# A change to a kernel

A Trainium2 kernel in raw Bass. Each change is traced through the code before it is run; then its result is given, and at the end why.

## The inputs

From the reference program:

~~~python
D_MODEL = 1024
BATCH = 1
SEQ = 128
DEPTH = 2
DEC_BATCH = 1
DEC_SEQ = 1024
PAST_LEN = 128
GRID_W = 64
MLA_HEADS = 6
MLA_Q_RANK = 384
MLA_KV_RANK = 256
MLA_NOPE_DIM = 64
MLA_ROPE_DIM = 32
MLA_V_DIM = 64
MLA_QK_DIM = MLA_NOPE_DIM + MLA_ROPE_DIM
MLA_WIDTH = MLA_HEADS * MLA_V_DIM
FNET_GROUPS = 4
FNET_GROUP_DIM = 64
FNET_WIDTH = FNET_GROUPS * FNET_GROUP_DIM
GQA_HEADS = 6
GQA_KV_HEADS = 2
GQA_HEAD_DIM = 64
GQA_GROUP = GQA_HEADS // GQA_KV_HEADS
GQA_WIDTH = GQA_HEADS * GQA_HEAD_DIM
MIX_WIDTH = MLA_WIDTH + FNET_WIDTH + GQA_WIDTH
IN_SIZES = (MLA_Q_RANK, MLA_KV_RANK, MLA_ROPE_DIM, FNET_WIDTH,
            GQA_WIDTH, GQA_KV_HEADS * GQA_HEAD_DIM, GQA_KV_HEADS * GQA_HEAD_DIM)
IN_WIDTH = sum(IN_SIZES)
D_FF = -(-8 * D_MODEL // (3 * 256)) * 256
ROPE_THETA = 10000.0
EPS = 1e-6
Q_BLOCK = 128
kernel_name = "hybrid_mla_fnet_gqa_diffusion_step"
~~~

The reference program's inputs, by name, type and shape:

~~~text
x_prompt: float32 [1, 128, 1024]
x_sample: float32 [1, 1024, 1024]
cache_mla_ckv: float32 [1, 2, 128, 256]
cache_mla_krope: float32 [1, 2, 128, 32]
cache_gqa_k: float32 [1, 2, 128, 2, 64]
cache_gqa_v: float32 [1, 2, 128, 2, 64]
c: float32 [1, 1024]
c_ctx: float32 [1024]
w_ada: float32 [2, 1024, 6144]
b_ada: float32 [2, 6144]
g_norm1: float32 [2, 1024]
g_norm2: float32 [2, 1024]
w_in: float32 [2, 1024, 1568]
g_q_a: float32 [2, 384]
w_q_up: float32 [2, 384, 576]
g_kv_a: float32 [2, 256]
w_kv_up: float32 [2, 256, 768]
g_q_head: float32 [2, 64]
g_k_head: float32 [2, 64]
w_out: float32 [2, 1024, 1024]
w_ffn_gate: float32 [2, 1024, 2816]
w_ffn_up: float32 [2, 1024, 2816]
w_ffn_down: float32 [2, 2816, 1024]
g_final: float32 [1024]
~~~

## The kernel

This version passes the check below. Parts that the changes do not touch are left out, as marked.

~~~python
from contextlib import ExitStack
import numpy as np
import concourse.bass as bass
from concourse import mybir
F32 = mybir.dt.float32
F32R = mybir.dt.float32r
ALU = mybir.AluOpType
ACT = mybir.ActivationFunctionType
AX_X = mybir.AxisListType.X
P = 128
D_MODEL, DEPTH, EPS = 1024, 2, 1e-6
CTX, LAT, PAST = 128, 1024, 128
T = CTX + LAT
KEYS = CTX + PAST + LAT
KT = KEYS // P
DK = D_MODEL // P
G, GW = 3, T // 3
NOPE, ROPE, VD, HEADS = 64, 32, 64, 6
# ... lines 19 to 36 left out
RING, STAGES = 6, 3
# ... lines 38 to 70 left out
    total, after = [0] * slots, []
# ... lines 72 to 80 left out
TILES, GROUPS = 18, 10
LAST_OF_GROUP = [9 * h + e for h in range(2) for e in (1, 3, 5, 7, 8)]
PAIRS = HEADS
PREP_AT = (3, 5, 7)
# ... lines 85 to 88 left out
def chunk_no(s, c=0):
    if s < 0:
        return chunk_no(s + TILES, c) - PAIR_CHUNKS
# ... lines 92 to 94 left out
def chunks_through(s):
    return chunk_no(s) + len(chunks_of(s))
PAIR_CHUNKS = 50
def products_at(s, first, last):
    if s - 4 in LAST_OF_GROUP:
        return LAST_OF_GROUP.index(s - 4)
    if not first and s + TILES - 4 in LAST_OF_GROUP:
        return LAST_OF_GROUP.index(s + TILES - 4) - GROUPS
# ... lines 103 to 112 stand in the diff
    ctx = ExitStack()
    with ctx:
# ... lines 115 to 119 left out
        at = [0]
        def place(name, shape, dt, offset):
            return nc.alloc_sbuf_tensor_at(name, shape, dt, offset=base + offset)
        def keep(name, shape, dt=F32):
            size = int(np.prod(shape[1:])) * 4
            size += -size % 32
            at[0] += size
            return place(name, shape, dt, at[0] - size)
        x = keep("x", [P, DK, T])
# ... lines 129 to 138 stand in the diff
        probs = place("probs", [P, 2, T], F32, rs_at)
        act_lo = place("act_lo", [P, 2, T], F32R, rs_at)
        ident = keep("ident", [P, P])
        ones = keep("ones", [P, P])
        head_ones = keep("head_ones", [P, P])
        mod = keep("mod", [P, DEPTH * 48, 2])
        vecs = keep("vecs", [P, 80])
        lmod = keep("lmod", [P, 48, 2])
        b_ada_t = keep("b_ada_t", [P, 96])
        lvec = keep("lvec", [P, 32])
        gs = keep("gs", [P, 2, DK, 2])
        silu_c = keep("silu_c", [P, 2, DK])
# ... lines 151 to 159 left out
        def phase(first, *tensors):
            got, off = [], ph + first
            for name, shape, dt in tensors:
                got.append(place(name, shape, dt, off))
                off += int(np.prod(shape[1:])) * 4
            assert off <= room, (tensors[-1][0], off - room)
            return got
# ... lines 167 to 169 left out
        EVB = EV_SLOTS * GW * 4
        ev_q, u_raw, u_hi, u_lo, a_hi, a_lo, r_raw, r_out = phase(
            0, ("ev_q", [P, EV_SLOTS, GW], F32), ("u_raw", [P, 2, T], F32), ("u_hi", [P, 2, T], F32R),
            ("u_lo", [P, 2, T], F32R), ("a_hi", [P, 9, 512], F32R), ("a_lo", [P, 9, 512], F32R),
            ("r_raw", [P, 2, 4, GW], F32), ("r_out", [P, RO_SLOTS, GW], F32))
        cache_t = place("cache_t", [P, 2, P], F32, rs_at + 3 * GW * 4)
        cq_raw, cq_hi, cq_lo, ckv_hi, ckv_lo, nat_out = phase(
            EVB, ("cq_raw", [P, 3, T], F32), ("cq_hi", [P, 3, T], F32R), ("cq_lo", [P, 3, T], F32R),
            ("ckv_hi", [P, 2, KEYS], F32R), ("ckv_lo", [P, 2, KEYS], F32R), ("nat_out", [P, 416], F32))
        cache_in, ctx_in = phase(EVB, ("cache_in", [P, 416], F32), ("ctx_in", [P, 4, P], F32))
        qst, vst, mq_hi, mq_lo, mk_hi, mk_lo, mv, gq2, gk2, gk_lo, gv2, pt_hi, pt_lo, o_both = phase(
            0, ("qst", [P, T], F32), ("vst", [P, KT, VD], F32), ("mq_hi", [P, T], F32R), ("mq_lo", [P, T], F32R),
            ("mk_hi", [P, KEYS], F32R), ("mk_lo", [P, KEYS], F32R), ("mv", [P, KT, P], F32R),
            ("gq2", [P, T], F32R), ("gk2", [P, KEYS], F32R), ("gk_lo", [P, KEYS], F32R), ("gv2", [P, KT, P], F32R),
# ... lines 184 to 192 stand in the diff
            return nc.dram_tensor(name, shape, F32, kind="Internal").ap()
        s_in = dram("s_in", (SCR_ROWS, T))
# ... lines 195 to 198 left out
        s_kn = dram("s_kn", (HEADS, NOPE, KEYS))
        s_kr = dram("s_kr", (ROPE, KEYS))
        s_gq = dram("s_gq", (HEADS, VD, T))
        s_gk = dram("s_gk", (2, VD, KEYS))
        s_v = dram("s_v", (KEYS, 8, VD))
        s_cc = dram("s_cc", (KVR, CTX))
        s_mix = dram("s_mix", (16, 64, T))
        def sem(name):
            return ctx.enter_context(nc.semaphore(name))
        unit_loaded = [sem(f"unit_loaded{i}") for i in range(STAGES)]
# ... lines 209 to 228 left out
        q_loaded, k_loaded, v_loaded = sem("q_loaded"), sem("k_loaded"), sem("v_loaded")
        prep_hi, prep_q, prep_k, prep_v = sem("prep_hi"), sem("prep_q"), sem("prep_k"), sem("prep_v")
# ... lines 231 to 237 stand in the diff
        gate_mm, up_mm, silu_done, act_f, act_h, act_done = (
            sem("gate_mm"), sem("up_mm"), sem("silu_done"), sem("act_f"), sem("act_h"), sem("act_done"))
        down_mm, down_add = sem("down_mm"), sem("down_add")
        pre_loaded, pre_const, pre_ident, pre_tr, pre_vec, pre_silu, pre_tab = (
            sem("pre_loaded"), sem("pre_const"), sem("pre_ident"), sem("pre_tr"), sem("pre_vec"), sem("pre_silu"),
            sem("pre_tab"))
# ... lines 244 to 250 stand in the diff
        w_in_v = a["w_in"].rearrange("l (k p) n -> l p k n", p=P)
        w_q_up_v = a["w_q_up"].rearrange("l (k p) (h n) -> l k p h n", p=P, h=HEADS)
        w_kv_up_v = a["w_kv_up"].rearrange("l (k p) (h c n) -> l k c p h n", p=P, h=HEADS, c=2)
        w_out_v = a["w_out"].rearrange("l (k p) n -> l p k n", p=P)
# ... lines 255 to 261 stand in the diff
            return slice(g * GW, (g + 1) * GW)
        def key_pieces(g):
            if g == 0:
                return [(0, CTX, 0), (CTX, GW, CTX + PAST)]
            return [(0, GW, g * GW + PAST)]
        def halves(g):
            return [(0, 0, CTX), (1, CTX, GW)] if g == 0 else [(1, g * GW, (g + 1) * GW)]
# ... lines 269 to 287 left out
        def settle(eng):
            eng.sem_inc(settled[eng], 1)
        @block.sync
        def _(sp):
            n = 0
            for src, r0, rn in (("c_ctx", 0, 8), ("c", 8, 8)):
                v = a[src] if src == "c_ctx" else a[src].rearrange("a d -> (a d)")
                sp.dma_start(vec_rows[r0:r0 + rn, :], v.rearrange("(k p) -> k p", p=P)).then_inc(pre_loaded, 16)
            sp.dma_start(vec_rows[16:32, :], a["g_norm1"].rearrange("l (k p) -> (l k) p", p=P)).then_inc(pre_loaded, 16)
            sp.dma_start(vec_rows[32:48, :], a["g_norm2"].rearrange("l (k p) -> (l k) p", p=P)).then_inc(pre_loaded, 16)
            sp.dma_start(vec_rows[48:56, :], a["g_final"].rearrange("(k p) -> k p", p=P)).then_inc(pre_loaded, 16)
            sp.dma_start(vec_rows[56:62, :], a["g_q_a"].rearrange("l (k p) -> (l k) p", p=P)).then_inc(pre_loaded, 16)
            sp.dma_start(vec_rows[62:66, :], a["g_kv_a"].rearrange("l (k p) -> (l k) p", p=P)).then_inc(pre_loaded, 16)
            for j, name in enumerate(("g_q_head", "g_k_head")):
                r0 = 66 + 2 * j
                sp.dma_start(vec_rows[r0:r0 + 2, 0:64], a[name]).then_inc(pre_loaded, 16)
                sp.dma_start(vec_rows[r0:r0 + 2, 64:128], a[name]).then_inc(pre_loaded, 16)
                for q in range(4):
                    sp.dma_start(vec_rows[r0 + 4:r0 + 6, 32 * q:32 * q + 32],
                                 a[name][:, 32 * (1 - q % 2):32 * (1 - q % 2) + 32]).then_inc(pre_loaded, 16)
            sp.dma_start(ada_rows[:, :], a["b_ada"].rearrange("l (k p) -> (l k) p", p=P)).then_inc(pre_loaded, 16)
            sp.dma_start(tab_in[:, 0:256], a["t_chan"]).then_inc(pre_loaded, 16)
            sp.dma_start(tab_in[:, 256:512], a["t_ctx"]).then_inc(pre_loaded, 16)
            for i in range(9):
                if i >= 2:
# ... lines 313 to 320 stand in the diff
                    sp.wait_ge(unit_split, l * UNITS + u + 1)
                    settle(sp)
                    dst = w_in_st[:, s, c0:c1 or unit_width(u)]
                    if dst_shape:
                        dst = dst.rearrange("p (k n) -> p k n", n=dst_shape)
                    sp.dma_start(dst, src).then_inc(unit_loaded[s], 16)
                def wait_ev_stored(jobs):
# ... lines 328 to 330 left out
                    for s, v in sorted(need.items()):
                        sp.wait_ge(ev_stored[s], l * EV_TOTAL[s] + v)
                        settle(sp)
# ... lines 334 to 340 left out
                def load_r(r):
# ... lines 342 to 346 left out
                    def get(dst, src):
                        sp.dma_start(dst, src).then_inc(r_loaded[s], 16)
# ... lines 349 to 390 left out
                for k in range(N_QUP):
                    load_unit(U_QUP + k, w_q_up_v[l, k, :, :, 0:NOPE], NOPE, 0, HEADS * NOPE)
                    sp.dma_start(w_in_st[:, (U_QUP + k) % STAGES, HEADS * NOPE:HEADS * (NOPE + ROPE)]
                                 .rearrange("p (h n) -> p h n", n=ROPE), w_q_up_v[l, k, :, :, NOPE:])\
                        .then_inc(unit_loaded[(U_QUP + k) % STAGES], 16)
# ... lines 396 to 398 left out
                for k in range(N_KVUP):
                    load_unit(U_KVUP + k, w_kv_up_v[l, k, 0], NOPE, 0, HEADS * NOPE)
                    sp.dma_start(w_in_st[:, (U_KVUP + k) % STAGES, HEADS * NOPE:HEADS * (NOPE + VD)]
                                 .rearrange("p (h n) -> p h n", n=VD), w_kv_up_v[l, k, 1])\
                        .then_inc(unit_loaded[(U_KVUP + k) % STAGES], 16)
# ... lines 404 to 454 left out
                def store_o(p, pi, g):
                    sp.wait_ge(o_done, pi * GROUPS + g + 1)
# ... lines 457 to 496 stand in the diff
                        sp.wait_ge(mix_split, l * G * DK + i - 3)
                    sp.dma_start(wk[:, i % 4, :], mix_v[k * P:(k + 1) * P, cols(g)]).then_inc(mix_loaded[i % 4], 16)
                for m in range(STAGES, N_OUT):
                    load_unit(U_OUT + m, w_out_v[l, :, :, m * P:(m + 1) * P], P)
                with sp.Fori(0, CHUNKS) as c:
                    for j in range(6):
                        s = (U_FFN + j) % STAGES
                        sp.wait_ge(unit_split, l * UNITS + c * 6 + U_FFN + j + 1)
                        if j < 4:
                            src = (w_gate_v, w_up_v)[j % 2][l, c, j // 2]
                            dst = w_in_st[:, s, :].rearrange("p (k n) -> p k n", n=P)
                        else:
                            src = w_down_v[l, c, j - 4]
                            dst = w_in_st[:, s, :].rearrange("p (k n) -> p k n", n=512)
                        sp.dma_start(dst, src).then_inc(unit_loaded[s], 16)
            for i in range(9):
                sp.wait_ge(y_ev_act, i + 1)
                sp.wait_ge(y_ev_dve, i + 1)
                dst = o["y_prompt"][0] if i == 0 else o["y_sample"][0, (i - 1) * P:i * P, :]
                sp.dma_start(dst, y_out[:, i % 2, :]).then_inc(y_stored[i % 2], 16)
            sp.wait_ge(y_stored[0], 5 * 16)
            sp.wait_ge(y_stored[1], 4 * 16)
            for s in range(EV_SLOTS):
                sp.wait_ge(ev_stored[s], DEPTH * EV_TOTAL[s])
            sp.wait_ge(nat_stored, DEPTH * 48)
        @block.gpsimd
        def _(pool):
            pool.memset(ident[:, :], 0.0).then_inc(pre_ident, 1)
# ... lines 525 to 527 left out
            with pool.Fori(0, DEPTH) as l:
# ... lines 529 to 539 left out
                def split_unit(u):
                    s, st, w = u % RING, u % STAGES, unit_width(u)
                    pool.wait_ge(unit_loaded[st], l * (STAGE_LOADS[st] * 16) + loads_through(u) * 16)
                    wait_slot_used(u - RING)
# ... lines 544 to 592 left out
                def pair(p, last=False):
                    pi = l * PAIRS + p
                    steps = [low_steps(False, pi * 2 + 1), () if last else low_steps(True, pi * 2 + 2)]
                    for s in range(TILES):
                        pool.wait_ge(inv_done, pi * TILES + s + 1)
                        settle(pool)
                        n = P if is_ctx(s) else T
                        pool.tensor_scalar(probs[:, s % 2, 0:n], probs[:, s % 2, 0:n], exp_inv[:, s:s + 1], 1.0,
                                           ALU.mult, ALU.mult).then_inc(p_done, 1)
# ... lines 602 to 609 stand in the diff
                    pair(p)
# ... lines 611 to 616 stand in the diff
                for u in range(U_FFN + 4, U_FFN + 6):
                    split_unit(u)
                with pool.Fori(1, CHUNKS) as c:
                    for j in range(6):
                        s, st = j, j % STAGES
                        n = l * UNITS + c * 6 + U_FFN + j
                        pool.wait_ge(unit_loaded[st], l * (STAGE_LOADS[st] * 16) + c * (6 // STAGES * 16)
# ... lines 624 to 628 left out
                        settle(pool)
# ... lines 630 to 633 left out
            for i in range(G * DK):
                g, k = divmod(i, DK)
                pool.wait_ge(sq_used, (2 * DEPTH + 1) * G * DK + 4)
                pool.wait_ge(stat_rs, DEPTH * STATS + g + 1)
# ... lines 638 to 641 left out
        def _(act):
# ... lines 643 to 672 left out
            with act.Fori(0, DEPTH) as l:
                act.wait_ge(lay_ready, l + 1)
                norm_x(l * STATS, l * (2 * G * DK), 0)
                def store_ev(e, ev):
                    act.wait_ge(ev_done, l * EVJ + e + 1)
                    s = e % EV_SLOTS
                    def put(dst, src):
                        act.dma_start(dst, src).then_inc(ev_stored[s], 16)
# ... lines 681 to 703 left out
                    elif e < E_QUP:
                        j = e - E_DFT - 1
                        r0, c0 = 384 + P * (j // 4), CTX + 256 * (j % 4)
# ... lines 707 to 743 left out
                def r_store(r):
                    kind, t, g = R_JOBS[r]
                    for n, (r_, i, k) in enumerate(R_USES):
# ... lines 747 to 750 left out
                        def put(dst, src):
                            act.dma_start(dst, src).then_inc(r_stored[s], 16)
# ... lines 753 to 798 left out
                def exp_tile(pi, s):
                    act.wait_ge(max_done, pi * TILES + s + 1)
                    if s >= 2:
                        act.wait_ge(t_mm, pi * PAIR_CHUNKS + chunks_through(s - 2))
                    n = P if is_ctx(s) else T
                    nc.scalar.activation(probs[:, s % 2, 0:n], s_place(s)[:, 0:n], ACT.Exp,
                                         bias=neg_max[:, s % TILES:s % TILES + 1],
                                         accum_out=exp_sum[:, s % TILES:s % TILES + 1]).then_inc(exp_done, 1)
                def pair(p, first=False, last=False):
# ... lines 808 to 811 left out
                    for s in steps_of(last):
                        r = s - 2
                        if r < TILES:
                            b, q0 = group_of(r) % 2, P * ((r % 9) % 2)
                            for c, k0, n in chunks_of(r):
                                bank, col = t_place(r, c)
                                act.wait_ge(t_mm, pi * PAIR_CHUNKS + chunk_no(r, c) + 1)
                                if c == 0 and q0 == 0 and (group_of(r) >= 2 or not first):
                                    act.wait_ge(pv_mm, pi * GROUPS + group_of(r) - 1)
# ... lines 821 to 829 left out
                def out_both(pi, s, first, last):
                    g = products_at(s, first, last)
                    if g is not None:
                        n = CTX if g % 5 == 4 else 256
                        act.wait_ge(pv_mm, pi * GROUPS + g + 1)
                        act.wait_ge(o_done, pi * GROUPS + g)
                        nc.scalar.activation(o_both[0:64, 0, 0:n], ps[0:64, 7, 0:n], ACT.Copy)
                        nc.scalar.activation(o_both[0:64, 1, 0:n], ps[64:P, 7, 0:n], ACT.Copy).then_inc(both_done, 1)
# ... lines 838 to 843 left out
                with act.Fori(0, CHUNKS) as c:
                    for j in range(6):
# ... lines 846 to 849 left out
                        nc.scalar.activation(wk[:, j % 2, :], ps[:, 2 * g, 0:GW], ACT.Silu).then_inc(silu_done, 1)
            act.wait_ge(down_add, DEPTH * CHUNKS * G * DK + 6)
            norm_x(DEPTH * STATS, DEPTH * 2 * G * DK, None)
            for i in range(G * DK):
                g, k = divmod(i, DK)
                act.wait_ge(nx_mul, DEPTH * 2 * G * DK + i + 1)
# ... lines 856 to 863 left out
        def _(dve):
            nc.vector.memset(ones[:, :], 1.0).then_inc(unit_split, STAGES)
# ... lines 866 to 874 left out
            nc.vector.tensor_copy(b_ada_t[:, :], ps[:, 4, 128:224]).then_inc(pre_vec, 1)
            nc.vector.tensor_copy(chan_hi[:, :], tab_in[:, 0:256]).then_inc(pre_tab, 1)
            nc.vector.tensor_copy(cseq_hi[:, :, :], tab_in[:, 256:512].rearrange("p (c t) -> p c t", c=2))\
                .then_inc(pre_tab, 1)
            dve.wait_ge(pre_tab, 2)
            nc.vector.tensor_tensor(chan_lo[:, :], tab_in[:, 0:256], chan_hi[:, :].bitcast(F32), ALU.subtract)\
                .then_inc(pre_tab, 1)
            nc.vector.tensor_tensor(cseq_lo[:, :, :], tab_in[:, 256:512].rearrange("p (c t) -> p c t", c=2),
                                    cseq_hi[:, :, :].bitcast(F32), ALU.subtract).then_inc(pre_tab, 1)
            for i in range(9):
                dve.wait_ge(x_tr, 2 * i + 2)
# ... lines 886 to 899 stand in the diff
                dve.wait_ge(stat_y0, stat + 1)
                nc.vector.scalar_tensor_tensor(out=nt[:, 2, :], in0=nt[:, 1, :], scalar=-0.5, in1=nt[:, 1, :],
# ... lines 902 to 905 left out
                nc.vector.scalar_tensor_tensor(out=rs[:, slot, :], in0=nt[:, 2, :], scalar=1.5, in1=nt[:, 1, :],
                                               op0=ALU.add, op1=ALU.mult).then_inc(stat_rs, 1)
            def split_norm(n0):
                for i in range(G * DK):
                    g, k = divmod(i, DK)
# ... lines 911 to 915 left out
            with dve.Fori(0, DEPTH) as l:
                steps = [0]
                def link(ins):
                    steps[0] += 1
# ... lines 920 to 926 stand in the diff
                nc.vector.tensor_copy(lvec[:, 5:9], vecs[:, 66:74].rearrange("p (v l) -> p l v", l=DEPTH)[:, l])
                nc.vector.tensor_copy(lvec[:, 9:17], vecs[:, 16:32].rearrange("p (l k) -> p l k", l=DEPTH)[:, l])
                link(nc.vector.tensor_copy(lvec[:, 17:25],
                                           vecs[:, 32:48].rearrange("p (l k) -> p l k", l=DEPTH)[:, l]))
                q_gains = lvec[:, 5:9].rearrange("p (a b) -> p a b", b=2)[:, :, 0]
                nc.vector.tensor_scalar(q_gains, q_gains, GQA_SCALE, None, ALU.mult)
                def gain_and_scale(which):
                    for c in range(2):
                        ins = nc.vector.scalar_tensor_tensor(
                            out=gs[:, which, :, c], in0=lmod[:, 24 * which + 8:24 * which + 16, c], scalar=1.0,
                            in1=lvec[:, 9 + 8 * which:17 + 8 * which], op0=ALU.add, op1=ALU.mult)
# ... lines 938 to 942 left out
                def dft_high(i):
# ... lines 944 to 950 left out
                    nc.vector.tensor_copy(w_hi[:, u % RING, :], w_in_st[:, st, :]).then_inc(dft_hi, 1)
# ... lines 952 to 1042 left out
                for i, (c0, w) in enumerate(((0, P), (P, P), (256, ROPE), (288, P))):
# ... lines 1044 to 1046 left out
                    nc.vector.tensor_copy(nat_out[:, c0:c0 + w], ps[:, 6 + i % 2, 0:w]).then_inc(tr_ev, 1)
                def inverse(pi, s):
                    dve.wait_ge(exp_done, pi * TILES + s + 1)
                    i = s % TILES
                    nc.vector.reciprocal(exp_inv[:, i:i + 1], exp_sum[:, i:i + 1]).then_inc(inv_done, 1)
                def high_steps(mla, tiles_done, groups_done, y):
# ... lines 1053 to 1061 left out
                    def v_high():
                        dve.wait_ge(v_loaded, (y + 1) * 16)
                        dve.wait_ge(pv_mm, groups_done)
                        nc.vector.tensor_copy(v2[:, :, 0:VD], vst[:, :, :]).then_inc(prep_hi, 1)
                    return q_high, k_high, v_high
                for step in high_steps(True, l * PAIRS * TILES, l * PAIRS * GROUPS, l * 12):
                    step()
                def max_tile(pi, s):
                    dve.wait_ge(s_mm, pi * TILES + s + 1)
                    n = P if is_ctx(s) else T
                    nc.vector.tensor_reduce(neg_max[:, s % TILES:s % TILES + 1], s_place(s)[:, 0:n], AX_X, ALU.max,
                                            negate=True).then_inc(max_done, 1)
                def out_sum(pi, s, first, last):
                    g = products_at(s, first, last)
# ... lines 1076 to 1090 stand in the diff
                             () if last else high_steps(True, pi * TILES + 9, pi * GROUPS + 5, pi * 2 + 2)]
                    if first:
# ... lines 1093 to 1096 left out
                    for s in steps_of(last):
                        r = s - 2
                        if s < TILES and s % 9 + 1 in PREP_AT and steps[s // 9]:
                            steps[s // 9][PREP_AT.index(s % 9 + 1)]()
                        if s < TILES or not last:
                            max_tile(pi, s)
                        if s <= TILES or not last:
                            inverse(pi, s - 1)
                        if r < TILES:
                            b, q0 = group_of(r) % 2, P * ((r % 9) % 2)
                            for c, k0, n in chunks_of(r):
                                bank, col = t_place(r, c)
                                dve.wait_ge(pt_hi_done, pi * PAIR_CHUNKS + chunk_no(r, c) + 1)
                                nc.vector.tensor_tensor(
                                    pt_lo[:, b, k0:k0 + n, q0:q0 + P],
                                    ps[:, bank, col:col + n * P].rearrange("p (k t) -> p k t", t=P),
# ... lines 1113 to 1136 stand in the diff
                for i in range(G * DK):
                    g, k = divmod(i, DK)
# ... lines 1139 to 1143 left out
                def add_gated(m, g, gate, bank, done):
                    for c, c0, c1 in halves(g):
                        ins = nc.vector.scalar_tensor_tensor(
                            out=x[:, m, c0:c1], in0=ps[:, bank, c0 - g * GW:c1 - g * GW],
                            scalar=lmod[:, gate + m, c:c + 1], in1=x[:, m, c0:c1], op0=ALU.mult, op1=ALU.add)
# ... lines 1149 to 1183 left out
        def _(pe):
# ... lines 1185 to 1191 left out
            nc.tensor.transpose(ps[:, 4, 0:74], vec_rows[0:74, :], ident[0:74, 0:74])
            nc.tensor.transpose(ps[:, 4, 128:224], ada_rows[:, :], ident[0:96, 0:96]).then_inc(pre_tr, 1)
            for i in range(9):
                pe.wait_ge(x_loaded[i % 2], (i // 2 + 1) * 16)
                for half in range(2):
                    pe.wait_ge((x_ev_act, x_ev_dve)[half], i)
                    for j in range(4):
                        k = 4 * half + j
                        ins = nc.tensor.transpose(ps[:, half, j * P:(j + 1) * P], x_in[:, i % 2, k * P:(k + 1) * P],
# ... lines 1201 to 1215 stand in the diff
                    pe.wait_ge(sq_done, n0 + i + 1)
                    nc.tensor.matmul(ps[:, 5 + g, 0:GW], ones[:, :], wk[:, i % 4, :], start=(k == 0),
                                     stop=(k == DK - 1)).then_inc(sq_used, 1)
            with pe.Fori(0, DEPTH) as l:
                def unit(u, n):
                    pe.wait_ge(unit_split, l * UNITS + u + 1 + STAGES)
# ... lines 1222 to 1255 left out
                def a_part(i, f, cs):
                    c0 = 256 * f + 128 * cs
# ... lines 1258 to 1305 left out
                for i, (c0, w) in enumerate(((0, P), (P, P), (256, ROPE), (288, P))):
# ... lines 1307 to 1309 left out
                    nc.tensor.transpose(ps[0:w, 6 + i % 2, 0:P], cache_in[:, c0:c0 + w], ident[:, :]).then_inc(tr_mm, 1)
# ... lines 1311 to 1330 left out
                for i, w in enumerate((P, P, ROPE, P)):
                    pe.wait_ge(tr_ev, l * 8 + 3 + i)
                    settle(pe)
                    nc.tensor.transpose(ps[:, 6 + i % 2, 0:w], ctx_in[0:w, i, :], ident[0:w, 0:w]).then_inc(tr_mm, 1)
# ... lines 1335 to 1337 left out
                def scores(pi, s, first):
# ... lines 1339 to 1342 left out
                    if s >= 2:
                        pe.wait_ge(exp_done, pi * TILES + s - 1)
# ... lines 1345 to 1348 left out
                    for c0, n, k0 in parts:
                        if c0 == 1024 and s >= 3 - (not first):
                            pe.wait_ge(pt_lo_done, pi * PAIR_CHUNKS + chunk_no(s - 3) + 1)
# ... lines 1352 to 1359 left out
                def products(pi, g, s):
                    if g % 5 == 0:
                        pe.wait_ge(prep_v, pi * 2 + 1 + g // 5)
                    pe.wait_ge(pt_lo_done, pi * PAIR_CHUNKS + chunks_through(min(s - 3, TILES - 1)))
                    pe.wait_ge(both_done, pi * GROUPS + g)
# ... lines 1365 to 1371 left out
                    ins.then_inc(pv_mm, 1)
                def pair(p, first=False, last=False):
# ... lines 1374 to 1377 left out
                    for s in steps_of(last):
                        if s < TILES or not last:
# ... lines 1380 to 1382 left out
                        if r >= TILES:
# ... lines 1384 to 1386 left out
                        pe.wait_ge(p_done, pi * TILES + r + 1)
                        for c, k0, n in chunks_of(r):
                            bank, col = t_place(r, c)
                            if c == 0 and (s - 1 < TILES or not last):
# ... lines 1391 to 1398 stand in the diff
                                kt = k0 + j
                                ins = nc.tensor.transpose(ps[:, bank, col + j * P:col + (j + 1) * P],
                                                          probs[:, r % 2, kt * P:(kt + 1) * P], ident[:, :])
# ... lines 1402 to 1416 stand in the diff
                pair(5, last=True)
                for u in range(U_OUT, U_FFN):
                    m = u - U_OUT
                    wh, wl = unit(u, P)
                    for g in range(G):
# ... lines 1422 to 1426 left out
                        for k in range(DK):
                            ins = mm3(ps[:, n % 6, 0:GW], wh[:, k, :], wl[:, k, :], h_hi[:, k, cols(g)],
# ... lines 1429 to 1433 left out
                with pe.Fori(0, CHUNKS) as c:
                    c6 = l * (CHUNKS * 6) + c * 6
                    c24 = l * (CHUNKS * G * DK) + c * (G * DK)
                    def ffn_unit(j, n):
                        pe.wait_ge(unit_split, l * UNITS + c * 6 + U_FFN + j + 1 + STAGES)
# ... lines 1439 to 1524 left out
    for name, shape in _OUTS:
# ... lines 1526 to 1529 left out
~~~

## The check

Each version is built for the chip and then run in the instruction-level simulator with its race detector on. The run must end, and the outputs must be finite and agree with the reference within bounds. A version can fail by a data race, a semaphore race, a deadlock, NaN or inf, wrong values, a read of memory that it has not written, or a refusal by the build. The simulator fills memory that was never written with NaN and refuses most reads of bytes that still belong to an earlier tile. The race detector takes semaphore waits and drains, with what follows from them, as order. Queue order serves between TensorE's matmuls and transposes, except in the row-tile case below; on another engine it does not order a compute instruction's write after an earlier compute instruction's read, whatever the distance. It also counts as data races, when nothing orders them, two engines on one PSUM bank and 32-partition quadrant, reads included; two matmuls from different row tiles of one tiling mode into one bank and quadrant; and two Pool instructions in which different Q7 cores both read or both write the same 16 partitions, the cores being counted from each operand's start partition. A wait on an engine's compute instruction covers its earlier compute instructions. Most reads of SBUF or PSUM bytes last written under another tensor's name are refused, padding included.

## Change 1, to the kernel above

~~~diff
--- before.py
+++ after.py
@@ -103,10 +103,9 @@
     return None
 def steps_of(last):
     return range(2, TILES + (4 if last else 2))
-ADA_FIRST = 16
-ADA_OWN = [8, 6, 6, 6, 6]
-ADA_NEXT = [0, 4, 4, 4, 4]
-assert ADA_FIRST + sum(ADA_OWN) == 48 and sum(ADA_NEXT) == ADA_FIRST
+ADA_PRE, ADA_AT = 4, (10, 19)
+ADA_FIRST = 4 * ADA_PRE
+assert 12 - ADA_PRE == 4 * len(ADA_AT)
 def group_of(s):
     return 5 * (s // 9) + (s % 9) // 2
 def build(nc, a, o):
@@ -129,10 +128,12 @@
         w_hi = keep("w_hi", [P, RING, 1024], F32R)
         w_lo = keep("w_lo", [P, RING, 1024], F32R)
         w_in_st = keep("w_stage", [P, STAGES, 1024])
-        ada_buf = place("ada_buf", [P, 2 * RING, DK, P], F32, at[0] - (2 * RING + STAGES) * 4096)
+        ring_at = at[0] - (2 * RING + STAGES) * 4096
+        ada_buf = place("ada_buf", [P, 2, DK, 512], F32, ring_at)
+        ada_row = place("ada_row", [P, 512], F32, ring_at + (RING + 2) * 4096)
+        o_sum = place("o_sum", [P, 2, 256], F32, ring_at + (RING + 3) * 4096)
         wk = keep("wk", [P, 4, GW])
         kst = place("kst", [P, KEYS], F32, at[0] - 4 * GW * 4)
-        o_sum = place("o_sum", [P, 256], F32, at[0] - 4 * GW * 4 + KEYS * 4)
         rs_at = at[0]
         rs = keep("rs", [P, 3, GW])
         nt = keep("nt", [P, 3, GW])
@@ -184,9 +185,10 @@
             ("pt_hi", [P, 2, 9, 256], F32R), ("pt_lo", [P, 2, 9, 256], F32R),
             ("o_both", [P, 2, 256], F32))
         ADA_SLOTS = 4
-        ada_w, vec_rows, ada_rows, tab_in, x_in = phase(
+        ada_w, vec_rows, ada_rows, tab_in, x_in, pre_row = phase(
             0, ("ada_w", [P, ADA_SLOTS, DK, 512], F32), ("vec_rows", [80, P], F32), ("ada_rows", [96, P], F32),
-            ("tab_in", [P, 512], F32), ("x_in", [P, 2, D_MODEL], F32))
+            ("tab_in", [P, 512], F32), ("x_in", [P, 2, D_MODEL], F32),
+            ("pre_row", [P, 2, 512], F32))
         y_out, = phase(0, ("y_out", [P, 2, D_MODEL], F32))
         ps = ctx.enter_context(nc.psum_tensor("ps", [P, 8, 512], F32))
         def dram(name, shape):
@@ -231,7 +233,8 @@
         s_mm, max_done, exp_done, inv_done, p_done = (
             sem("s_mm"), sem("max_done"), sem("exp_done"), sem("inv_done"), sem("p_done"))
         t_mm, pt_hi_done, pt_lo_done = sem("t_mm"), sem("pt_hi_done"), sem("pt_lo_done")
-        pv_mm, both_done, o_done, o_stored = sem("pv_mm"), sem("both_done"), sem("o_done"), sem("o_stored")
+        pv_mm, both_done, o_done = sem("pv_mm"), sem("both_done"), sem("o_done")
+        o_stored = [sem(f"o_stored{i}") for i in range(2)]
         mix_loaded = [sem(f"mix_loaded{i}") for i in range(4)]
         mix_hi, mix_split = sem("mix_hi"), sem("mix_split")
         out_mm, out_add = sem("out_mm"), sem("out_add")
@@ -244,7 +247,9 @@
         x_loaded = [sem(f"x_loaded{i}") for i in range(2)]
         x_tr, x_ev_act, x_ev_dve = sem("x_tr"), sem("x_ev_act"), sem("x_ev_dve")
         ada_loaded = [sem(f"ada_loaded{i}") for i in range(ADA_SLOTS)]
-        late_loaded, late_mm, late_ev = sem("late_loaded"), sem("late_mm"), sem("late_ev")
+        late_loaded, late_mm, late_row, late_tr, late_ev = (
+            sem("late_loaded"), sem("late_mm"), sem("late_row"), sem("late_tr"), sem("late_ev"))
+        ada_row_done, ada_tr = sem("ada_row_done"), sem("ada_tr")
         ada_mm, ada_ev = sem("ada_mm"), sem("ada_ev")
         y_mod, y_tr, y_ev_act, y_ev_dve = sem("y_mod"), sem("y_tr"), sem("y_ev_act"), sem("y_ev_dve")
         y_stored = [sem(f"y_stored{i}") for i in range(2)]
@@ -255,7 +260,6 @@
         w_gate_v = a["w_ffn_gate"].rearrange("l (k p) (c t n) -> l c t p k n", p=P, t=2, n=P)
         w_up_v = a["w_ffn_up"].rearrange("l (k p) (c t n) -> l c t p k n", p=P, t=2, n=P)
         w_down_v = a["w_ffn_down"].rearrange("l (c k p) (h n) -> l c h p k n", k=2, p=P, h=2)
-        w_ada_u = a["w_ada"].rearrange("l (k p) (u n) -> l u p k n", p=P, n=P)
         w_ada_v = a["w_ada"].rearrange("l (k p) (q n) -> l q p k n", p=P, n=512)
         mix_v = s_mix.rearrange("h r t -> (h r) t")
         def cols(g):
@@ -313,8 +317,11 @@
                     sp.wait_ge(x_tr, 2 * (i - 1))
                 src = a["x_prompt"][0] if i == 0 else a["x_sample"][0, (i - 1) * P:i * P, :]
                 sp.dma_start(x_in[:, i % 2, :], src).then_inc(x_loaded[i % 2], 16)
-            for q in range(ADA_FIRST // 4):
-                sp.dma_start(ada_w[:, q, :, :], w_ada_v[0, q]).then_inc(ada_loaded[q], 16)
+            for i in range(DEPTH * ADA_PRE):
+                s = i % ADA_SLOTS
+                if i >= ADA_SLOTS:
+                    sp.wait_ge(ada_mm, i - ADA_SLOTS + 1)
+                sp.dma_start(ada_w[:, s, :, :], w_ada_v[i // ADA_PRE, i % ADA_PRE]).then_inc(ada_loaded[s], 16)
             with sp.Fori(0, DEPTH) as l:
                 def load_unit(u, src, dst_shape=None, c0=0, c1=None):
                     s = u % STAGES
@@ -457,40 +464,39 @@
                     settle(sp)
                     row = p if g < 5 else 10 + p
                     c0, n = (0, CTX) if g % 5 == 4 else (CTX + 256 * (g % 5), 256)
-                    sp.dma_start(s_mix[row, :, c0:c0 + n], o_sum[0:64, 0:n]).then_inc(o_stored, 16)
+                    sp.dma_start(s_mix[row, :, c0:c0 + n], o_sum[0:64, g % 2, 0:n]).then_inc(o_stored[g % 2], 16)
                 load_mla(0, l * 12)
-                def load_ada(p, j, first):
+                def load_ada(p, j):
                     if j == 0:
-                        sp.wait_ge(late_mm, l * 5 + p)
+                        sp.wait_ge(late_mm, l * 8 + (p - 1) * 2)
                         settle(sp)
-                    if first:
-                        src = w_ada_u[l, ADA_FIRST + j]
-                    elif j < ADA_OWN[1]:
-                        src = w_ada_u[l, ADA_FIRST + ADA_OWN[0] + (p - 1) * ADA_OWN[1] + j]
-                    else:
-                        src = w_ada_u[DEPTH - 1, (p - 1) * ADA_NEXT[1] + j - ADA_OWN[1]]
-                    sp.dma_start(ada_buf[:, j, :, :], src).then_inc(late_loaded, 16)
+                    w, k = j // 4, 2 * (j % 4)
+                    sp.dma_start(ada_buf[:, w, k:k + 2, :], w_ada_v[l, ADA_PRE + (p - 1) * 2 + w][:, k:k + 2, :])\
+                        .then_inc(late_loaded, 16)
                 def pair(p, kv, first=False, last=False):
                     pi = l * PAIRS + p
                     load_gqa(p, kv, pi * 2 + 1)
-                    if not first:
-                        for g in range(2):
-                            store_o(p - 1, pi - 1, GROUPS - 2 + g)
-                            if not last:
-                                load_ada(p, g, first)
-                    for g in range(GROUPS if last else GROUPS - 2):
+                    for n in range(GROUPS):
+                        g = n - 2
                         if g == 3 and not last:
                             load_mla(p + 1, pi * 2 + 2)
-                        store_o(p, pi, g)
-                        if not last:
-                            load_ada(p, g if first else g + 2, first)
+                        if g >= 0:
+                            store_o(p, pi, g)
+                        elif not first:
+                            store_o(p - 1, pi - 1, GROUPS + g)
+                        if not first and not last and n < 8:
+                            load_ada(p, n)
+                    if last:
+                        for g in range(GROUPS - 2, GROUPS):
+                            store_o(p, pi, g)
                 pair(0, 0, first=True)
                 with sp.Fori(1, 3) as p:
                     pair(p, 0)
                 with sp.Fori(3, 5) as p:
                     pair(p, 1)
                 pair(5, 1, last=True)
-                sp.wait_ge(o_stored, (l + 1) * PAIRS * GROUPS * 16)
+                for i in range(2):
+                    sp.wait_ge(o_stored[i], (l + 1) * (PAIRS * GROUPS // 2 * 16))
                 for i in range(G * DK):
                     g, k = divmod(i, DK)
                     if i >= 4:
@@ -602,8 +608,8 @@
                         if s % 9 in PREP_AT and steps[s // 9]:
                             steps[s // 9][PREP_AT.index(s % 9)](pi * TILES + s + 1)
                         elif last and s % 9 in PREP_AT:
-                            if s == 9 + PREP_AT[0]:
-                                pool.wait_ge(late_mm, (l + 1) * 5)
+                            if s % 9 == PREP_AT[0]:
+                                pool.wait_ge(late_ev, (l + 1) * 8)
                                 settle(pool)
                             split_unit(U_OUT + PREP_AT.index(s % 9))
                 with pool.Fori(0, 3) as p:
@@ -611,6 +617,9 @@
                 with pool.Fori(3, 5) as p:
                     pair(p)
                 pair(5, last=True)
+                for i in range(2):
+                    pool.wait_ge(o_stored[i], (l + 1) * (PAIRS * GROUPS // 2 * 16))
+                settle(pool)
                 for u in range(U_OUT + STAGES, U_FFN + 4):
                     split_unit(u)
                 norm_mul(l * (2 * G * DK) + G * DK, l * STATS + STATS - G)
@@ -886,14 +895,22 @@
                 nc.vector.tensor_copy(x[:, 4:8, i * P:(i + 1) * P], ps[:, 1, :].rearrange("p (k t) -> p k t", k=4))\
                     .then_inc(x_ev_dve, 1)
             dve.wait_ge(pre_vec, 2)
-            for q in range(ADA_FIRST // 4):
-                dve.wait_ge(ada_mm, q + 1)
-                got = ps[:, 2 + q % 2, 0:8].rearrange("p (n c) -> p n c", c=2)
-                for c in range(2):
-                    ins = nc.vector.tensor_tensor(mod[:, 4 * q:4 * q + 4, c], got[:, :, c], b_ada_t[:, 4 * q:4 * q + 4],
-                                                  ALU.add)
-                ins.then_inc(ada_ev, 1)
-            dve.wait_ge(ada_ev, ADA_FIRST // 4)
+            for i in range(DEPTH * ADA_PRE + 1):
+                if i < DEPTH * ADA_PRE:
+                    dve.wait_ge(ada_mm, i + 1)
+                    if i >= 2:
+                        dve.wait_ge(ada_tr, i - 1)
+                    nc.vector.tensor_copy(pre_row[0:2, i % 2, :], ps[0:2, 2 + i % 2, :]).then_inc(ada_row_done, 1)
+                if i:
+                    l0, q = divmod(i - 1, ADA_PRE)
+                    dve.wait_ge(ada_tr, i)
+                    got = ps[:, 4 + (i - 1) % 2, 0:8].rearrange("p (n c) -> p n c", c=2)
+                    u0 = 48 * l0 + 4 * q
+                    for c in range(2):
+                        ins = nc.vector.tensor_tensor(mod[:, u0:u0 + 4, c], got[:, :, c], b_ada_t[:, u0:u0 + 4],
+                                                      ALU.add)
+                    ins.then_inc(ada_ev, 1)
+            dve.wait_ge(ada_ev, DEPTH * ADA_PRE)
             dve.wait_ge(x_ev_act, 9)
             dve.wait_ge(x_ev_dve, 9)
             def newton(stat, slot):
@@ -920,7 +937,6 @@
                     ins.then_inc(dve_step, 1)
                     dve.wait_ge(dve_step, l * DVE_STEPS + steps[0])
                 mod_l = mod[:, :, :].rearrange("p (l n) c -> p l n c", l=DEPTH)
-                b_l = b_ada_t[:, :].rearrange("p (l n) -> p l n", l=DEPTH)
                 nc.vector.tensor_copy(lmod[:, 0:ADA_FIRST, :], mod_l[:, l, 0:ADA_FIRST])
                 nc.vector.tensor_copy(lvec[:, 0:3], vecs[:, 56:62].rearrange("p (l k) -> p l k", l=DEPTH)[:, l])
                 nc.vector.tensor_copy(lvec[:, 3:5], vecs[:, 62:66].rearrange("p (l k) -> p l k", l=DEPTH)[:, l])
@@ -1076,15 +1092,22 @@
                     if g is not None:
                         n = CTX if g % 5 == 4 else 256
                         dve.wait_ge(both_done, pi * GROUPS + g + 1)
-                        dve.wait_ge(o_stored, (pi * GROUPS + g) * 16)
-                        nc.vector.tensor_tensor(o_sum[0:64, 0:n], o_both[0:64, 0, 0:n], o_both[0:64, 1, 0:n], ALU.add)\
+                        if g >= 2 or not first:
+                            dve.wait_ge(o_stored[g % 2], (pi * (GROUPS // 2) + g // 2) * 16)
+                        nc.vector.tensor_tensor(o_sum[0:64, g % 2, 0:n], o_both[0:64, 0, 0:n], o_both[0:64, 1, 0:n], ALU.add)\
                             .then_inc(o_done, 1)
-                def add_bias(dst, u0, bias):
-                    n = bias.shape[-1]
-                    got = ps[:, 6, 2 * u0:2 * (u0 + n)].rearrange("p (n c) -> p n c", c=2)
+                def ada_chunk(p, w):
+                    n = l * 8 + (p - 1) * 2 + w
+                    dve.wait_ge(late_mm, n + 1)
+                    nc.vector.tensor_copy(ada_row[0:2, :], ps[0:2, 6, :]).then_inc(late_row, 1)
+                    dve.wait_ge(late_tr, n + 1)
+                    got = ps[:, 6, 0:8].rearrange("p (n c) -> p n c", c=2)
+                    dst = mod[:, :, :].rearrange("p (l q n) c -> p l q n c", l=DEPTH, n=4)
+                    bias = b_ada_t[:, :].rearrange("p (l q n) -> p l q n", l=DEPTH, n=4)
+                    q = (p - 1) * 2 + ADA_PRE + w
                     for c in range(2):
-                        ins = nc.vector.tensor_tensor(dst[:, :, c], got[:, :, c], bias, ALU.add)
-                    return ins
+                        ins = nc.vector.tensor_tensor(dst[:, l, q, :, c], got[:, :, c], bias[:, l, q, :], ALU.add)
+                    ins.then_inc(late_ev, 1)
                 def pair(p, first=False, last=False):
                     pi = l * PAIRS + p
                     steps = [high_steps(False, pi * TILES, pi * GROUPS, pi * 2 + 1),
@@ -1113,24 +1136,13 @@
                                     pt_hi[:, b, k0:k0 + n, q0:q0 + P].bitcast(F32), ALU.subtract)\
                                     .then_inc(pt_lo_done, 1)
                         out_sum(pi, s, first, last)
-                    if not last:
-                        dve.wait_ge(late_mm, l * 5 + p + 1)
-                        if first:
-                            add_bias(mod_l[:, l, ADA_FIRST:24], 0, b_l[:, l, ADA_FIRST:24]).then_inc(late_ev, 1)
-                        else:
-                            own = mod[:, :, :].rearrange("p (l g n) c -> p l g n c", l=DEPTH, n=6)
-                            own_b = b_ada_t[:, :].rearrange("p (l g n) -> p l g n", l=DEPTH, n=6)
-                            nxt = mod[:, 48 * (DEPTH - 1):48 * (DEPTH - 1) + ADA_FIRST, :]\
-                                .rearrange("p (g n) c -> p g n c", n=4)
-                            nxt_b = b_ada_t[:, 48 * (DEPTH - 1):48 * (DEPTH - 1) + ADA_FIRST]\
-                                .rearrange("p (g n) -> p g n", n=4)
-                            add_bias(own[:, l, p + 3], 0, own_b[:, l, p + 3])
-                            add_bias(nxt[:, p - 1], 6, nxt_b[:, p - 1]).then_inc(late_ev, 1)
+                        if not first and not last and s in ADA_AT:
+                            ada_chunk(p, ADA_AT.index(s))
                 pair(0, first=True)
                 with dve.Fori(1, 5) as p:
                     pair(p)
                 pair(5, last=True)
-                dve.wait_ge(late_ev, (l + 1) * 5)
+                dve.wait_ge(late_ev, (l + 1) * 8)
                 nc.vector.memset(eps_t[:, 5:6], 0.0)
                 link(nc.vector.tensor_copy(lmod[:, ADA_FIRST:48, :], mod_l[:, l, ADA_FIRST:48]))
                 link(gain_and_scale(1))
@@ -1201,15 +1213,23 @@
                                                   ident[:, :])
                     ins.then_inc(x_tr, 1)
             pe.wait_ge(pre_silu, 1)
-            for q in range(ADA_FIRST // 4):
-                pe.wait_ge(ada_loaded[q], 16)
-                if q >= 2:
-                    pe.wait_ge(ada_ev, q - 1)
-                for j in range(4):
+            for i in range(DEPTH * ADA_PRE + 1):
+                if i < DEPTH * ADA_PRE:
+                    pe.wait_ge(ada_loaded[i % ADA_SLOTS], (i // ADA_SLOTS + 1) * 16)
+                    if i >= 2:
+                        pe.wait_ge(ada_row_done, i - 1)
                     for k in range(DK):
-                        ins = nc.tensor.matmul(ps[:, 2 + q % 2, 2 * j:2 * j + 2], ada_w[:, q, k, j * P:(j + 1) * P],
-                                               silu_c[:, :, k], start=(k == 0), stop=(k == DK - 1))
-                ins.then_inc(ada_mm, 1)
+                        ins = nc.tensor.matmul(ps[0:2, 2 + i % 2, :], silu_c[:, :, k], ada_w[:, i % ADA_SLOTS, k, :],
+                                               start=(k == 0), stop=(k == DK - 1))
+                    ins.then_inc(ada_mm, 1)
+                if i:
+                    pe.wait_ge(ada_row_done, i)
+                    if i >= 3:
+                        pe.wait_ge(ada_ev, i - 2)
+                    for j in range(4):
+                        ins = nc.tensor.transpose(ps[:, 4 + (i - 1) % 2, 2 * j:2 * j + 2],
+                                                  pre_row[0:2, (i - 1) % 2, j * P:(j + 1) * P], ident[0:2, 0:2])
+                    ins.then_inc(ada_tr, 1)
             def sum_squares(n0):
                 for i in range(G * DK):
                     g, k = divmod(i, DK)
@@ -1391,8 +1411,10 @@
                                 pe.wait_ge(exp_done, pi * TILES + s)
                             if c == 1 and (r >= 1 or not first):
                                 pe.wait_ge(pt_lo_done, pi * PAIR_CHUNKS + chunks_through(r - 1))
+                            if c == 1 and r == 9 and not first and not last:
+                                pe.wait_ge(late_ev, l * 8 + (p - 1) * 2 + 1)
                             if c == 1 and r == 0 and not first:
-                                pe.wait_ge(late_ev, l * 5 + p)
+                                pe.wait_ge(late_ev, l * 8 + (p * 2 - 2 if not last else 8))
                             if c == 2 and g is not None:
                                 pe.wait_ge(both_done, pi * GROUPS + g + 1)
                             for j in range(n):
@@ -1402,15 +1424,23 @@
                             ins.then_inc(t_mm, 1)
                             if c == 0 and g is not None:
                                 products(pi, g, s)
-                    if not last:
-                        units = 8 if first else 10
-                        pe.wait_ge(late_loaded, l * (48 * 16) + (8 * 16 if first else p * (10 * 16) + 8 * 16))
-                        pe.wait_ge(pt_lo_done, pi * PAIR_CHUNKS + chunks_through(TILES - 2))
-                        for j in range(units):
-                            for k in range(DK):
-                                ins = nc.tensor.matmul(ps[:, 6, 2 * j:2 * j + 2], ada_buf[:, j, k, :], silu_c[:, :, k],
-                                                       start=(k == 0), stop=(k == DK - 1))
-                        ins.then_inc(late_mm, 1)
+                        if not first and not last and s in ADA_AT:
+                            ada_chunk(p, ADA_AT.index(s))
+                def ada_chunk(p, w):
+                    pi = l * PAIRS + p
+                    n = l * 8 + (p - 1) * 2 + w
+                    pe.wait_ge(late_loaded, n * (4 * 16) + 4 * 16)
+                    pe.wait_ge(pt_lo_done, pi * PAIR_CHUNKS + chunks_through(ADA_AT[w] - 3))
+                    for k in range(DK):
+                        ins = nc.tensor.matmul(ps[0:2, 6, :], silu_c[:, :, k], ada_buf[:, w, k, :],
+                                               start=(k == 0), stop=(k == DK - 1))
+                    ins.then_inc(late_mm, 1)
+                    pe.wait_ge(late_row, n + 1)
+                    settle(pe)
+                    for j in range(4):
+                        ins = nc.tensor.transpose(ps[:, 6, 2 * j:2 * j + 2], ada_row[0:2, j * P:(j + 1) * P],
+                                                  ident[0:2, 0:2])
+                    ins.then_inc(late_tr, 1)
                 pair(0, first=True)
                 with pe.Fori(1, 5) as p:
                     pair(p)
~~~

### Trace

1. The hunks in diff order.
- Constants: `ADA_PRE` = 4, `ADA_AT` = (10, 19), `ADA_FIRST` = 16.
- Placement: `ada_buf`, `ada_row` and a two-slot `o_sum` go over the `w_hi`/`w_lo` ring; `o_sum` leaves `wk`.
- Phase list: `pre_row`, 4 KiB, at its end.
- Semaphores: `o_stored` becomes two; `late_row`, `late_tr`, `ada_row_done`, `ada_tr` are new.
- The view `w_ada_u` is dropped.
- SP preamble: eight loads over four `ada_w` slots.
- SP pair: `load_ada` rewritten, eight DMAs on `late_loaded` for pairs 1 to 4; `store_o` alternates slots.
- Pool: waits on `late_ev`, then on both `o_stored` before `U_OUT + STAGES`.
- DVE preamble: row copies and bias adds, banks 2 to 5.
- DVE pair: `ada_chunk` in bank 6, `out_sum` with slots; `b_l` goes.
- PE preamble: wide matmuls, then transposes. PE pair: `ada_chunk` at s = 10 and 19, with waits on `late_ev`.

2. Placement. `ring_at` is the start of `w_hi`. `ada_buf` is 2*8*512*4 = 32768 bytes, so it takes `w_hi` slots 0 to 5 and `w_lo` slots 0 and 1. `ada_row` sits in `w_lo` slot 2 and `o_sum` (2048 bytes) in slot 3. Does an early split in pair 5 hit `o_sum`? `w_out` yields eight units, and the Pool FFN loop uses `s, st = j, j % STAGES`, so `U_FFN` is a multiple of 6 and `U_OUT` has ring slot 4. The three early splits take slots 4, 5 and 0. Slot 0 of `w_lo` lies in `ada_buf`, and `pool.wait_ge(late_ev, (l + 1) * 8)` stands before it. Slots 1 to 3 follow only after both `o_stored` totals, 30 stores each per layer. This closes.

3. Preamble loads. For i = 4, SP waits for `ada_mm` 1, and slot 0 has its own semaphore at 16 then 32. For i = 7 the wait is `ada_mm` 4. Each slot has one DMA in flight, so each threshold has one meaning.

4. Preamble PE and DVE. PE i = 0 writes `ps[0:2, 2, :]`; DVE copies to `pre_row` slot 0 and increments `ada_row_done` to 1. PE i = 1 does its matmuls to bank 3, then waits for 1 and transposes into bank 4. DVE i = 1 copies the second row, waits for `ada_tr` 1 and adds the bias. At i = 2 PE waits for `ada_row_done` 1 before reusing bank 2, and DVE waits for `ada_tr` 1 before reusing `pre_row` slot 0. At i = 3 PE waits for `ada_ev` 1 before reusing bank 4. On the last trip, i = 8, only the transpose and the add remain. Does bank 4 still have the old vector transposes unread? DVE waits for `pre_vec` 2 before its first `ada_row_done`, and that count comes from the copies out of bank 4. Closed. Every `pre_row` byte read (partitions 0 and 1) is written first under that name.

5. `o_stored`. Group g of pair pi has pi*5 + g//2 earlier stores in its slot. For pi = 0, g = 2 the wait on slot 0 is 16; for pi = 3, g = 9 it is (15 + 4)*16 on slot 1, exactly the earlier stores of that parity. At most one DMA per slot is open at each wait, so the split keeps the counts exact.

6. Bank 6 in the pair. At s = 10 r is 8, a context tile; 50 chunks per pair is 16*3 + 2*1, so a context tile has one chunk. PE waits for `pt_lo_done` through tile 7, which closes the previous use of the c = 1 place. At s = 11 r = 9 and c = 1 waits for `late_ev` of chunk 0. At s = 19 the same shape holds for r = 17, and the next pair's r = 0 waits for `p * 2 - 2` plus the layer base. Row reads and transposes are chained by `late_row` and `late_tr`. Does PE waiting for `late_row` stall DVE? DVE reaches its chunk at the end of step 10 and needs nothing of PE step 11. No cycle shows.

7. `ada_buf` writes. At n = 0 SP does `store_o` of group 8 of the previous pair, then waits for `late_mm` at l*8 + (p - 1)*2, so both halves have been read by the previous pair. In pair 1 the `o_done` wait lies behind PE's up-projection units. The overwrite is ordered.

8. `late_loaded`. All eight loads of a pair run `.then_inc(late_loaded, 16)`. PE waits with `pe.wait_ge(late_loaded, n * (4 * 16) + 4 * 16)`. For l = 0, p = 1, w = 0 the threshold is 64, meant as loads j = 0 to 3. Can load j = 4 add to the count before that wait passes? Its issue point is n = 4, after `store_o(p, pi, 2)`, which waits for `o_done` of group 2. `LAST_OF_GROUP[2]` is 5, so group 2's products run at s = 9 and `out_sum` follows in DVE's step 9. PE's chunk is at s = 10, after those products. So nothing holds j = 4 until the wait has passed. Load j = 5 needs group 3, whose products are at s = 11, behind PE's chunk, so it is ordered.

9. Does SP anywhere wait for j = 0 to 3 to land before it issues j = 4? In `load_ada` the only wait is at `j == 0`, on `late_mm`; the `o_done` waits concern other data, and `settle(sp)` only increments. So j = 3 (issued after group 1, s = 7) and j = 4 can both be in flight. The Trainium skill's DMA page says that two DMAs in flight on one semaphore can let a count be met by the later one's early engine completions, and that one queue does not order completions. So 64 can be reached with, say, 60 from j = 0 to 3 and 4 from j = 4, while `ada_buf[:, 0, 6:8, :]` is still landing. The same occurs for p = 2, 3, 4 and for layer 1.

10. The second chunk: for w = 1 the threshold 128 is the sum of all eight loads, and the next pair's j = 0 waits for the `late_mm` that follows. That one is exact. The removed wait was also on a whole pair's total, so its threshold admitted no extra load; the new half-way threshold is the difference.

11. The remaining indices agree: `q = (p - 1) * 2 + ADA_PRE + w` runs 4 to 11 on both the load and the bias side, and `mod` columns 16 to 47 are filled before `lmod` copies them behind `late_ev` (l + 1)*8. No wrong index is seen.

12. Ranking. The one place left open is the wait of step 8: increments of j = 4 are unordered with PE's wait for the first half, so different increments can meet it. The data read behind that wait would be the consequence, a race on `ada_buf`, but the semaphore fault is named first. It depends on order relations and not on timing, so a detector working from order should meet it in layer 0, pair 1. The expectation is a failure by a semaphore race, with some doubt whether DMAs of one queue are taken as ordered.

Verdict before the run: it fails with a semaphore race (chance of passing: 17 in 100).

### Result

The version failed with a semaphore race.

~~~text
SemaphoreRace: SP (I-1145) increments semaphore 203:late_loaded from 64 to 80 and is not ordered after PE (I-12474)'s wait for it >= 64, which can be met by SP (I-1113) (incremented it to 48), SP (I-1127) (incremented it to 64) and also by SP (I-1127) (incremented it to 64) and this update: on hardware the wait may pass after either.
~~~

## Trying a fix

Steps 8 and 9 found this fault. The increment of `late_loaded` from 64 to 80 is load j = 4; PE's wait for 64 is the w = 0 chunk of layer 0, pair 1. Each half of `ada_buf` needs its own count, without holding back the loads.

~~~diff
--- before.py
+++ after.py
@@ -248,6 +248,7 @@
         x_tr, x_ev_act, x_ev_dve = sem("x_tr"), sem("x_ev_act"), sem("x_ev_dve")
         ada_loaded = [sem(f"ada_loaded{i}") for i in range(ADA_SLOTS)]
-        late_loaded, late_mm, late_row, late_tr, late_ev = (
-            sem("late_loaded"), sem("late_mm"), sem("late_row"), sem("late_tr"), sem("late_ev"))
+        late_loaded = [sem(f"late_loaded{i}") for i in range(2)]
+        late_mm, late_row, late_tr, late_ev = (
+            sem("late_mm"), sem("late_row"), sem("late_tr"), sem("late_ev"))
         ada_row_done, ada_tr = sem("ada_row_done"), sem("ada_tr")
         ada_mm, ada_ev = sem("ada_mm"), sem("ada_ev")
@@ -473,5 +474,5 @@
                     w, k = j // 4, 2 * (j % 4)
                     sp.dma_start(ada_buf[:, w, k:k + 2, :], w_ada_v[l, ADA_PRE + (p - 1) * 2 + w][:, k:k + 2, :])\
-                        .then_inc(late_loaded, 16)
+                        .then_inc(late_loaded[w], 16)
                 def pair(p, kv, first=False, last=False):
                     pi = l * PAIRS + p
@@ -1430,5 +1431,5 @@
                     pi = l * PAIRS + p
                     n = l * 8 + (p - 1) * 2 + w
-                    pe.wait_ge(late_loaded, n * (4 * 16) + 4 * 16)
+                    pe.wait_ge(late_loaded[w], l * (4 * 4 * 16) + p * (4 * 16))
                     pe.wait_ge(pt_lo_done, pi * PAIR_CHUNKS + chunks_through(ADA_AT[w] - 3))
                     for k in range(DK):
~~~

Each semaphore receives four loads per pair, 64 counts, and 256 per layer, so `l * 256 + p * 64` is the exact total of its half. The next load of either half lies behind `late_mm` of both chunks of the previous pair, so no uncounted increment can meet a wait. The patch needs one more semaphore, which likely fits. The larger risk is a second fault in the pair schedule or bank 6 that the first one hid. Chance of passing: 83 in 100.

The patched version passed the check.

The run confirms that the per-half counts meet the checker's order rules; the patched version was not run on a chip. The patch cures the fault and adds no wait, so the half-way start and SP's early loads stay. It gives up one more semaphore, and the build accepted it. The code shows no other wait on `late_loaded` to mend, though left-out lines cannot be read.

## Why change 1 failed

The rule, from the message and the Trainium skill's DMA page: an increment that a wait does not count must be ordered after that wait or after the increments that the wait counts, since DMAs in flight on one semaphore post per-engine increments. Load j = 4 is ordered after neither. A chip would be harmed: PE could read `ada_buf[:, 0]` while it is still landing (not run).

The first kernel waited once per pair, for the whole pair's total, and the next pair's first load waited on `late_mm`.

The trace in hindsight. Steps 8 and 9 decided it, and both hold.

Step 2's "`U_FFN` is a multiple of 6" is inferred from the Pool loop. Step 6's tile and chunk layout and step 7's "up-projection units" rest partly on left-out lines.

The result settles step 12's doubt: the checker does not take the queue's order as ordering these increments. The patched version, whose per-half counts are exact, shows no race on `ada_buf` either.

To carry over. When a consumer that waited for a batch's full DMA total is changed to start on part of it, check whether loads of the rest on the same semaphore can be issued both before that partial wait has passed and before the loads that it counts are known to have landed.
